# A change to a kernel

A Trainium2 kernel in raw Bass. Each change is traced through the code before it is run; then its result is given, and at the end why.

## The inputs

From the reference program:

~~~python
D_MODEL = 1024
BATCH = 1
SEQ = 512
DEPTH = 4
DEC_BATCH = 8
DEC_SEQ = 4
PAST_LEN = 1024
PAGE_SIZE = 128
N_MIXERS = 3
N_A = (DEPTH + 2) // 3
N_B = (DEPTH + 1) // 3
N_C = DEPTH // 3
DN_ALPHA = (2.0 * DEPTH) ** 0.25
DN_BETA = (8.0 * DEPTH) ** -0.25
EPS = 1e-5
CONV_W = 4
LRU_W = D_MODEL
LRU_BLOCKS = 16
LRU_BS = LRU_W // LRU_BLOCKS
LRU_C = 8.0
ATT_HEADS = 8
ATT_DH = D_MODEL // (2 * ATT_HEADS)
ATT_W = ATT_HEADS * 2 * ATT_DH
Q_BLOCK = 128
SSD_INNER = 2 * D_MODEL
SSD_HEADDIM = 64
SSD_HEADS = SSD_INNER // SSD_HEADDIM
SSD_GROUPS = 8
SSD_HPG = SSD_HEADS // SSD_GROUPS
SSD_STATE = 128
SSD_CONV_DIM = SSD_INNER + 2 * SSD_GROUPS * SSD_STATE
SSD_PROJ = SSD_INNER + SSD_CONV_DIM + SSD_HEADS
SSD_CHUNK = 128
POOL_NUM, POOL_DEN = 5, 4
kernel_name = 'hybrid_rglru_diffattn_ssd_decode_step'
~~~

The reference program's inputs, by name, type and shape:

~~~text
x_prompt: float32 [1, 512, 1024]
x_sample: float32 [8, 4, 1024]
cache_k: float32 [1, 80, 128, 8, 2, 64]
cache_v: float32 [1, 80, 128, 8, 128]
page_table: int32 [8, 8]
state_lru_conv: float32 [2, 8, 3, 1024]
state_lru_h: float32 [2, 8, 1024]
state_ssd_conv: float32 [1, 8, 3, 4096]
state_ssd_h: float32 [1, 8, 32, 64, 128]
ln_g: float32 [4, 1024]
ln_b: float32 [4, 1024]
a_in_w: float32 [2, 1024, 2048]
a_conv_w: float32 [2, 4, 1024]
a_conv_b: float32 [2, 1024]
a_gate_r_w: float32 [2, 16, 64, 64]
a_gate_r_b: float32 [2, 1024]
a_gate_i_w: float32 [2, 16, 64, 64]
a_gate_i_b: float32 [2, 1024]
a_lambda: float32 [2, 1024]
a_out_w: float32 [2, 1024, 1024]
b_in_w: float32 [1, 1024, 4096]
b_lambda: float32 [1, 4, 64]
b_subln_w: float32 [1, 128]
b_out_w: float32 [1, 1024, 1024]
c_in_w: float32 [1, 1024, 6176]
c_conv_w: float32 [1, 4, 4096]
c_conv_b: float32 [1, 4096]
c_dt_bias: float32 [1, 32]
c_a_log: float32 [1, 32]
c_d: float32 [1, 32]
c_norm_w: float32 [1, 2048]
c_out_w: float32 [1, 2048, 1024]
~~~

## The kernel

This version passes the check below. Parts that the changes do not touch are left out, as marked.

~~~python
import itertools
import math
from contextlib import ExitStack, contextmanager
import concourse.bass as bass
from concourse import mybir
F32 = mybir.dt.float32
F32R = mybir.dt.float32r
I32 = mybir.dt.int32
ALU = mybir.AluOpType
ACT = mybir.ActivationFunctionType
AX = mybir.AxisListType
P = 128
D = 1024
KT = D // P
SEQ, NB, DT = 512, 8, 4
NS = NB * DT
T = SEQ + NS
# ... lines 18 to 23 left out
HALF = SEQ // 2
# ... lines 25 to 29 left out
HEADS, DH = 8, 64
PAGES, PAGE = 8, 128
GROUPS, HPG, HD, STATE = 8, 4, 64, 128
# ... lines 33 to 41 left out
LOW_TILES = 2
SLOT_A = [0, 128]
USE_A = [0, 120]
SLOT_B = USE_B = 24
SLOT_C = USE_C = 64
class Chain:
    def __init__(self, eng, sem):
        self.eng, self.sem, self.count = eng, sem, 0
    def __call__(self, instruction):
        instruction.then_inc(self.sem, 1)
        self.count += 1
        self.eng.wait_ge(self.sem, self.count)
# ... lines 54 to 70 left out
    k.gh, k.gl = k.g[:, 0:KT, :], k.g[:, KT:2 * KT, :]
# ... lines 72 to 74 left out
    k.wh = [sb(f"w_high{j}", [P, KT, P], F32R) for j in range(2)]
    k.wl = [sb(f"w_low{j}", [P, KT, P], F32R) for j in range(2)]
# ... lines 77 to 84 left out
    k.proj = ps("proj", [P, 2, 512])
    k.proj_lo = ps("proj_lo", [P, 512])
# ... lines 87 to 103 left out
    k.sem = {}
    for name in names:
        k.sem[name] = ctx.enter_context(nc.semaphore(name))
    return k
def load_slot(sp, k, s, par, rows):
    sp.wait_ge(k.sem["w_lo"], s)
    sp.dma_start(k.raw[par][:], rows.rearrange("(k p) n -> p k n", p=P)).then_inc(k.sem[f"w_landed{par}"], 16)
def split_high(act, k, s, half, par):
    act.wait_ge(k.sem[f"w_landed{par}"], 16 * half + 16)
    act.wait_ge(k.sem["pe_slot"], s)
    act.activation(k.wh[par][:], k.raw[par][:], ACT.Copy).then_inc(k.sem["w_hi"], 1)
def split_low(pool, k, s, par):
    pool.wait_ge(k.sem["w_hi"], s + 1)
    pool.wait_ge(k.sem["pe_slot"], s)
    for c in range(0, KT, LOW_TILES):
        tiles = slice(c, c + LOW_TILES)
        step = pool.tensor_tensor(k.wl[par][:, tiles, :], k.raw[par][:, tiles, :], k.wh[par][:, tiles, :], ALU.subtract)
    step.then_inc(k.sem["w_lo"], 1)
# ... lines 122 to 127 left out
def multiply_slot(pe, k, s, par, use, use_half, upar, mh, ml, between=None):
    pe.wait_ge(k.sem["w_lo"], s + 2)
    pe.wait_ge(k.sem[f"p_evac{upar}"], use_half)
    for cols, out in ((slice(HALF, T), k.proj[:, upar, 0:T - HALF]), (slice(0, HALF), k.proj_lo[:, 0:HALF])):
        if cols.start == 0:
            if between:
                between(mm)
            pe.wait_ge(k.sem["s_evac"], use)
# ... lines 136 to 138 left out
    mm.then_inc(k.sem["pe_slot"], 1)
def multiply_as_made(pe, k, s, use, mh, ml, made, steps):
    pe.wait_ge(k.sem["w_lo"], s + 2)
    pe.wait_ge(k.sem["p_evac0"], use // 2)
    pe.wait_ge(k.sem["s_evac"], use)
    for count, tiles in steps:
        pe.wait_ge(k.sem[made], count)
        for cols, out in ((slice(HALF, T), k.proj[:, 0, 0:T - HALF]), (slice(0, HALF), k.proj_lo[:, 0:HALF])):
            for i in tiles:
                for n, (w, m) in enumerate(((k.wh, mh), (k.wh, ml), (k.wl, mh))):
                    mm = pe.matmul(out, w[0][:, i, :], m[:, i, cols],
                                   start=i == 0 and n == 0, stop=i == KT - 1 and n == 2)
    mm.then_inc(k.sem["pe_slot"], 1)
def multiply_new_x(pe, k, s, use, layer):
    multiply_as_made(pe, k, s, use, k.xh, k.xl, "x_tile", [(KT * (layer - 1) + i + 1, (i,)) for i in range(KT)])
def await_slot(eng, k, s):
    eng.wait_ge(k.sem["pe_slot"], s + 2)
# ... lines 156 to 168 left out
        cols = slice(q * D, (q + 1) * D)
# ... lines 170 to 180 left out
        for at, n, src in parts:
# ... lines 182 to 185 left out
def prologue_pool(pool, k, chain):
    sem = k.sem
    for t, v in ((k.ident, 0.0), (k.tri, 1.0), (k.ones_d, 1.0 / D), (k.eps, EPS), (k.gw, 0.0), (k.u, 0.0)):
# ... lines 189 to 191 left out
    pool.affine_select(out=k.tri[:], in_=k.tri[:], compare_op=ALU.is_ge, fill=0.0,
                       base=0, pattern=[[1, P]], channel_multiplier=-1).then_inc(sem["consts"], 1)
    split_low(pool, k, 0, 0)
def prologue_tensor(pe, k, a):
    sem = k.sem
    pe.wait_ge(sem["consts"], 1)
    landed = [0, 0]
    for j, (_, _, n, parts) in enumerate(row_jobs(a)):
# ... lines 200 to 208 left out
def prologue_vector(dve, k, a, chain):
    sem = k.sem
    dve.wait_ge(sem["consts"], 1)
    for j, (kind, c, n, _) in enumerate(row_jobs(a)):
# ... lines 213 to 218 left out
        if j == CH - 1:
            dve.wait_ge(sem["x_split"], 1)
            dve.tensor_tensor(k.xl[:], k.xT[:], k.xh[:], ALU.subtract).then_inc(sem["x_ready"], 1)
# ... lines 222 to 227 left out
    for j in range(2):
        for n, factor in enumerate((4.0, -4.0, -8.0)):
# ... lines 230 to 248 left out
def prologue_scalar(act, k, a):
    split_high(act, k, 0, 0, 0)
# ... lines 251 to 253 left out
def a_sync(sp, k, a, o, j, nxt):
    s0, sem = SLOT_A[j], k.sem
    g_w = [a["a_gate_r_w"][j], a["a_gate_i_w"][j]]
    def gates(i, block):
        sp.wait_ge(sem["gates_done"], 8 * j + i)
        for n in range(2):
            for h in range(2):
                sp.dma_start(k.gw[h * 64:h * 64 + 64, n, h * 64:h * 64 + 64],
                             g_w[n][bass.ds(block[h], 1), :, :].rearrange("o a b -> (o a) b")).then_inc(sem["gw_landed"], 16)
    sp.wait_ge(sem["consts"], 1 + j)
    if 3 * j == k.last:
        for n, v in enumerate((a["ln_g"], a["ln_b"])):
            sp.dma_start(k.ygb[:, n, :], v[k.last:k.last + 1, :].broadcast_to([P, D])).then_inc(sem["y_params"], 16)
    for i in range(0, KT - 1):
        cols = [i * P + P + D, i * P + P]
        block = [2 * i, 2 * i + 1]
# ... lines 270 to 277 stand in the diff
        if nxt:
            load_slot(sp, k, s0 + 24 + h, h, nxt[h])
ROOTS = {1: (0, 1), 3: (2, 3), 5: (4, 5), 6: (6,), 7: (7,)}
ROOT_OF = {i: n for n, tiles in enumerate(ROOTS.values()) for i in tiles}
def a_tensor(pe, k, j):
    s0, u0, sem = SLOT_A[j], USE_A[j], k.sem
    def gates(i):
# ... lines 285 to 288 left out
        for g in range(2):
            pe.matmul(k.s[:, g, :], k.gw[:, g, :], k.cx[:, 0:SEQ], start=True, stop=True)
        for g in range(2):
            mm = pe.matmul(k.r[:, 0, g * NS:g * NS + NS], k.gw[:, g, :], k.cx[:, SEQ:T], start=True, stop=True)
        mm.then_inc(sem["gates_done"], 1)
    if j == 0:
        pe.wait_ge(sem["x_ready"], 1)
    for i in range(KT):
        if i == 0 and j:
            multiply_new_x(pe, k, s0, u0, 3)
        else:
            multiply_slot(pe, k, s0 + 2 * i, 0, u0 + 2 * i, u0 // 2 + i, 0, k.xh, k.xl,
# ... lines 301 to 314 stand in the diff
    def split(at):
        split_high(act, k, s0 + at, (s0 + at) // 2, at % 2)
    def row(i):
        n = KT * j + i
# ... lines 319 to 321 left out
        bank = k.proj[:, 0]
        act.activation(k.u[:, HIST:HIST + HALF], k.proj_lo[:, 0:HALF], ACT.Copy).then_inc(sem["s_evac"], 1)
        act.activation(k.u[:, HIST + HALF:SROW], bank[:, 0:SEQ - HALF], ACT.Copy)
        act.activation(k.u_s[:, :, HIST:WIN], bank[:, SEQ - HALF:T - HALF].rearrange("p (b t) -> p b t", b=NB),
                       ACT.Copy).then_inc(sem["p_evac0"], 1)
    def first_tap(i):
        act.wait_ge(sem["p_evac0"], u0 // 2 + i + 1)
# ... lines 329 to 331 left out
    def gate(i):
        n = KT * j + i
        await_slot(act, k, s0 + 2 * i + 1)
        act.wait_ge(sem["s_evac"], u0 + 2 * i)
        act.activation(k.tg[:, HALF:T], k.proj[:, 1, 0:T - HALF], ACT.Tanh, scale=0.5)
        act.activation(k.tg[:, 0:HALF], k.proj_lo[:, 0:HALF], ACT.Tanh, scale=0.5).then_inc(sem["tg_ready"], 1)
# ... lines 338 to 360 left out
    def roots(i):
        tiles = ROOTS[i]
        act.wait_ge(sem["q_in"], KT * j + i + 1)
        if KT * j + tiles[-1] > 1:
            act.wait_ge(sem["a_scan"], KT * j + tiles[-1] - 1)
        which = slice(tiles[0] % 2, tiles[-1] % 2 + 1)
        act.activation(k.rt[:, which, :], k.q[:, which, :], ACT.Sqrt, scale=0.25).then_inc(sem["rt_ready"], 1)
    def high(i):
        n = KT * j + i
        act.wait_ge(sem["a_scan"], n + 1)
        act.activation(k.gh[:, i, :], k.hg[i % 2][:], ACT.Copy).then_inc(sem["a_high"], 1)
    if j == 0:
# ... lines 373 to 381 stand in the diff
        if i < KT:
            row(i)
            split(2 * i + 2)
            first_tap(i)
# ... lines 386 to 392 left out
    high(KT - 2)
    high(KT - 1)
    out_scalar(act, k, s0 + 16, 3 * j, ahead=2)
    ln_scalar(act, k, 3 * j)
def a_vector(dve, k, j, chain):
    s0, u0, sem = SLOT_A[j], USE_A[j], k.sem
    first = slice(SEQ, T, DT)
    def inputs(i):
        n = KT * j + i
        dve.wait_ge(sem["ti_ready"], n + 1)
        dve.wait_ge(sem["conv_done"], n + 1)
        dve.scalar_tensor_tensor(k.gi[i % 2][:], k.ti[:], 1.0, k.cx[:], ALU.add, ALU.mult).then_inc(sem["gi_ready"], 1)
        dve.wait_ge(sem["t_ready"], n + 1)
        if i >= 2:
            dve.wait_ge(sem["rt_ready"], len(ROOTS) * j + ROOT_OF[i - 2] + 1)
        elif j:
            dve.wait_ge(sem["rt_ready"], len(ROOTS) * j)
        dve.scalar_tensor_tensor(k.q[:, i % 2, :], k.a2[:], 1.0, k.t[:], ALU.add, ALU.mult).then_inc(sem["q_in"], 1)
    def convolution(i):
        n, par = KT * j + i, k.par_a[j]
        dve.wait_ge(sem["a_row"], n + 1)
        dve.wait_ge(sem["gates_done"], n)
        for tap in (1, 2):
            chain(dve.scalar_tensor_tensor(k.conv[:], k.u[:, tap:tap + CW], par[:, i, tap:tap + 1], k.conv[:], ALU.mult, ALU.add))
        dve.scalar_tensor_tensor(k.cx[:, 0:SEQ], k.u[:, HIST:SROW], par[:, i, 3:4], k.conv[:, 0:SEQ], ALU.mult, ALU.add)
        dve.scalar_tensor_tensor(k.cx[:, SEQ:T].rearrange("p (b t) -> p b t", b=NB), k.u_s[:, :, HIST:WIN], par[:, i, 3:4],
                                 k.conv_s[:, :, 0:DT], ALU.mult, ALU.add).then_inc(sem["conv_done"], 1)
    def gate(i):
        sg = k.sg[i % 3]
        dve.wait_ge(sem["tg_ready"], KT * j + i + 1)
        dve.scalar_tensor_tensor(sg[:, 0:HALF], k.tg[:, 0:HALF], 1.0, k.proj_lo[:, 0:HALF], ALU.add, ALU.mult).then_inc(sem["s_evac"], 1)
        dve.scalar_tensor_tensor(sg[:, HALF:T], k.tg[:, HALF:T], 1.0, k.proj[:, 1, 0:T - HALF], ALU.add, ALU.mult).then_inc(sem["p_evac1"], 1)
    def low(i):
        n = KT * j + i
        dve.wait_ge(sem["a_high"], n + 1)
        dve.tensor_tensor(k.gl[:, i, :], k.hg[i % 2][:], k.gh[:, i, :], ALU.subtract).then_inc(sem["a_rest"], 1)
    def scan(i, following):
        n = KT * j + i
        a, gi, h = k.a[i % 2], k.gi[i % 2], k.h
        dve.wait_ge(sem["al_ready"], n + 1)
        dve.tensor_tensor(k.h0a[:], a[:, first], k.par_a[j][:, i, 32:40], ALU.mult).then_inc(sem["a_first"], 1)
        dve.wait_ge(sem["rt_ready"], len(ROOTS) * j + ROOT_OF[i] + 1)
        dve.wait_ge(sem["gi_ready"], n + 1)
        dve.tensor_tensor(gi[:], gi[:], k.rt[:, i % 2, :], ALU.mult).then_inc(sem["a_in"], 1)
        dve.wait_ge(sem["a_first"], n + 1)
        dve.memset(a[:, first], 0.0)
        if following < KT:
            gate(following)
        dve.wait_ge(sem["a_in"], n + 1)
        chain(dve.tensor_tensor(gi[:, first], gi[:, first], k.h0a[:], ALU.add))
        if n:
            dve.wait_ge(sem["a_scan"], n)
        chain(dve.tensor_tensor_scan(h[:], a[:], gi[:], 0.0, ALU.mult, ALU.add))
        dve.tensor_copy(k.tails[:, i, HN:AN], h[:, SEQ - 1:T:DT])
# ... lines 447 to 463 stand in the diff
        dve.wait_ge(sem["tails_out"], TAILS_OUT)
    dve.tensor_copy(k.tails_sb[0:3 * AN, 0:2 * P], k.x[0:3 * AN, 0:2 * P]).then_inc(sem["tails_read"], 1)
    dve.tensor_copy(k.tails_sb[0:2 * AN, 2 * P:3 * P], k.x[0:2 * AN, 2 * P:3 * P]).then_inc(sem["tails_read"], 1)
    out_vector(dve, k, s0 + 16, u0 + 16, 3 * j)
    ln_vector(dve, k, 3 * j, chain)
def a_pool(pool, k, j):
    s0, u0, sem = SLOT_A[j], USE_A[j], k.sem
    def low(at):
        split_low(pool, k, s0 + at, at % 2)
    def history(i):
        pool.wait_ge(sem["conv_done"], KT * j + i)
        pool.tensor_copy(k.u_s[:, :, 0:HIST], k.par_a[j][:, i, 8:32].rearrange("p (b t) -> p b t", b=NB)).then_inc(sem["a_hist"], 1)
    def tails(i):
        pool.wait_ge(sem["p_evac0"], u0 // 2 + i + 1)
        rows = k.u[:, UW - (NB + 1) * WIN:UW].rearrange("p (b t) -> p b t", t=WIN)[:, :, DT:WIN]
# ... lines 479 to 486 stand in the diff
        if i < KT - 1:
            history(i + 1)
        low(2 * i + 3)
    for at in range(2 * KT + 2, 3 * KT + (j == 0)):
        low(at)
def tails_stores(sp, k, o, j):
    sp.wait_ge(k.sem["tails_read"], 2 * j + 2)
    outputs = ((o["lru_conv_prompt"][j, 0], 0, HIST), (o["lru_conv_sample"][j].rearrange("b k d -> (b k) d"), HIST, NB * HIST),
               (o["lru_h_prompt"][j], HN, 1), (o["lru_h_sample"][j], HN + 1, NB))
    for r in range(3):
        for dst, at, rows in outputs:
            row = slice(r * AN + at, r * AN + at + rows)
# ... lines 499 to 503 left out
PAIRS, DUOS = HEADS // 2, NB // 2
def b_slot_order():
    slots = []
    for i in range(PAIRS + 1):
        if i < PAIRS:
            slots += [(i, n, kind, 2 * i + n // 3) for n, kind in enumerate((Q, K, V) * 2)]
        if i:
            slots += [(i, (6 if i < PAIRS else 4) + h, G, 2 * i - 2 + h) for h in range(2)]
    return slots
B_SLOTS = b_slot_order()
B_SLOT_AT = {(i, n): at for at, (i, n, _, _) in enumerate(B_SLOTS)}
def b_periods():
    for i in range(PAIRS + 2):
        for n in range(8 if i <= PAIRS else 4):
            yield i, n
class Period:
    def __init__(self, i, n):
        units, carry = 0 < i <= PAIRS, 1 < i
# ... lines 522 to 526 left out
        self.before = (u, n - 1) if n and units else (v, 7) if n == 0 and carry else None
# ... lines 528 to 533 left out
        self.turned = {3: (1,), 5: (2, 4), 7: (5, 6)}.get(n, ()) if i < PAIRS else ()
        self.slot = B_SLOT_AT.get((i, n))
        self.slot_before = B_SLOT_AT.get((i, n - 1) if n else (i - 1, 7))
def b_fill_order():
    order = {"s": [], "r": [], "x": []}
    for i, n in b_periods():
# ... lines 540 to 561 left out
        order["r"] += [("tokens", i, slot) for slot in p.turned]
    return {bank: {key: n for n, key in enumerate(keys)} for bank, keys in order.items()}
B_FILL = b_fill_order()
def b_may_fill(pe, k, bank, *key):
# ... lines 566 to 569 left out
    elif n:
# ... lines 571 to 580 left out
def layer_b_buffers(k):
# ... lines 582 to 587 left out
    k.qs = [k.sb(f"q_sample{h}", [P, NB, 32]) for h in range(2)]
# ... lines 589 to 594 left out
    even = k.sb("past_k_feat", [P, 2, PAGES * P])
    def keys(tiles, first):
        flat = tiles.rearrange("p (h t) n -> p h (t n)", h=2)
        return flat[:, :, first * T:first * T + PAGES * P]
    odd = keys(k.out[:], 6)
    k.kts = [[even[:], odd]] * (PAIRS - 1) + [[even[:], keys(k.xT[:, 0:4, :], 0)]]
    k.pps = k.sb("p_sample", [P, PAGES * P])
    k.ppn = k.sb("p_new", [P, NS])
    k.ws = k.sb("w_sample", [P, PAGES + 1, 4, 8])
    k.vo = k.conv[:, 0:P]
    k.kb = [k.sb(f"k_pages{h}", [P, 4, 2 * P]) for h in range(2)]
    k.vb = [k.sb(f"v_pages{n}", [P, PAGES, 2 * P]) for n in range(2)]
    k.pm, k.pl, k.st = k.sb("p_max", [P, 2]), k.sb("p_sum", [P, 2]), k.sb("s_stats", [P, 6])
    k.negq = k.conv[:, P:2 * P]
    k.qsel = k.sb("q_select", [NS, NB, 32])
# ... lines 610 to 615 left out
    k.table = k.sb("table", [1, NB * PAGES], I32)
# ... lines 617 to 619 left out
def b_sync(sp, k, a, o, nxt):
    sem, s0 = k.sem, SLOT_B
# ... lines 622 to 626 left out
    keys = a["cache_k"][0].rearrange("n t h c d -> n t (h c d)")
    values = a["cache_v"][0].rearrange("n t h d -> n t (h d)")
    def page_pair(n):
        low, high = (sp.value_load(k.table[0:1, n + g:n + g + 1], min_val=0, max_val=79) for g in range(2))
# ... lines 631 to 638 stand in the diff
            sp.reg_alu(one, both, 7, ALU.logical_shift_right)
        else:
            sp.reg_alu(one, both, PAGE - 1, ALU.bitwise_and)
        return sp.snap(one, donate=True, min_val=0, max_val=79)
# ... lines 643 to 649 left out
    def value_pages(u, d, free=None):
        for b in range(2):
            if free:
                sp.wait_ge(sem["x_done"], B_FILL["x"]["values", *free] + 1)
            for g in range(PAGES):
# ... lines 655 to 659 left out
    def stores(u):
        sp.wait_ge(sem["tok_ready"], u + 1)
        cols = slice(2 * P * u, 2 * P * u + 2 * P)
# ... lines 663 to 665 left out
    for i, n in b_periods():
        p = Period(i, n)
        if p.slot is not None:
            at = p.slot + 2
            if at < len(B_SLOTS):
# ... lines 671 to 676 stand in the diff
            value_pages(0, 0)
        if p.unit:
            u, following = p.unit[0], (p.unit[0], n + 1) if n < 7 else (p.unit[0] + 1, 0)
            if following[0] < PAIRS:
                for half in range(2):
                    key_pages(*following, half, p.unit)
        if p.valued:
            u, d = p.valued
            following = (u, d + 1) if d < DUOS - 1 else (u + 1, 0)
            if following[0] < PAIRS:
                value_pages(*following, p.valued)
        if 1 <= i <= PAIRS and n == 0:
            stores(i - 1)
    out_sync(sp, k, s0 + 32, a["b_out_w"][0], 1, 4)
    for h in range(2):
        load_slot(sp, k, s0 + 40 + h, h, nxt[h])
def b_pool(pool, k, chain):
    sem = k.sem
# ... lines 695 to 701 left out
    blocks = k.negs[:].rearrange("p (b t) -> p b t", b=NB)
    chain(pool.affine_select(out=blocks, in_=blocks, compare_op=ALU.is_ge, fill=NEG,
                             base=DT - 1, pattern=[[DT, NB], [0, DT]], channel_multiplier=-1))
    sel = k.qsel[:].rearrange("p b (c t) -> p b c t", t=DT)
    chain(pool.affine_select(out=sel, in_=sel, compare_op=ALU.not_equal, fill=1.0,
                             base=0, pattern=[[-DT, NB], [0, 8], [-1, DT]], channel_multiplier=1))
# ... lines 708 to 714 left out
    b_filled(pool, k, "s", "duo", PAIRS - 1, DUOS - 1)
    pool.tensor_tensor(k.xT[:, 0:6, :], k.xh[:, 0:6, :], k.xl[:, 0:6, :], ALU.add).then_inc(sem["x_back"], 1)
    pool.wait_ge(sem["b_head"], PAIRS)
    pool.tensor_tensor(k.xT[:, 6:8, :], k.xh[:, 6:8, :], k.xl[:, 6:8, :], ALU.add).then_inc(sem["x_back"], 1)
    low_parts(pool, k, SLOT_B + 34, 7)
def b_tensor(pe, k):
    sem, s0, u0 = k.sem, SLOT_B, USE_B
    pe.wait_ge(sem["b_consts"], 1)
    def slot_half(at, high):
        par = at % 2
        if high:
            cols, out = slice(HALF, T), k.proj[:, par, 0:T - HALF]
            pe.wait_ge(sem["w_lo"], s0 + at + 2)
            pe.wait_ge(sem[f"p_evac{par}"], (u0 + at) // 2)
        else:
            cols, out = slice(0, HALF), k.proj_lo[:, 0:HALF]
            pe.wait_ge(sem["s_evac"], u0 + at)
        for i in range(KT):
            for n, (w, x) in enumerate(((k.wh, k.xh), (k.wh, k.xl), (k.wl, k.xh))):
                mm = pe.matmul(out, w[par][:, i, :], x[:, i, cols], start=i == 0 and n == 0, stop=i == KT - 1 and n == 2)
        if not high:
            mm.then_inc(sem["pe_slot"], 1)
# ... lines 737 to 746 left out
    def prompt_scores(u, n):
# ... lines 748 to 752 left out
        for m in range(2):
            rows = slice(64 * m, 64 * m + 64)
# ... lines 755 to 807 left out
    def duo_values(u, d):
# ... lines 809 to 813 left out
        for g in range(PAGES + 1):
            for b in range(2):
                for h in range(2):
                    at = 64 * b + 32 * h
                    if g < PAGES:
# ... lines 819 to 832 left out
        mm = pe.matmul(k.s[:, 0, :], k.ones_d[:], k.sq[0][:, 0, 0:SEQ], start=True, stop=True)
# ... lines 834 to 836 left out
    def tokens(i, slot):
        b_may_fill(pe, k, "r", "tokens", i, slot)
        out = r_of(k, "tokens", i, slot)
        if slot < 6:
            src = (k.kf[i % 2] if slot % 3 == K else k.vf)[slot // 3]
            pe.wait_ge(sem[f"k_made{slot // 3}" if slot % 3 == K else f"v_made{slot // 3}"], i + 1)
            for g in range(QB):
                t = pe.transpose(out[:, g * P:(g + 1) * P], src[:, g * P:(g + 1) * P], k.ident[:])
        else:
# ... lines 846 to 851 stand in the diff
            duo_scores(*p.scored)
        if p.valued:
            new_weights(*p.valued)
        if p.norm:
            mean_squares(*p.norm)
        if p.unit:
            past_keys(*p.unit, 0)
        if p.slot == 0:
# ... lines 860 to 865 stand in the diff
            prompt_weights(*p.before)
        if p.unit:
            prompt_scores(*p.unit)
        if p.valued:
            duo_values(*p.valued)
        if p.out:
# ... lines 872 to 885 stand in the diff
    b_filled(eng, k, "r", "keys", u, n, q)
    if n >= 2:
        b_filled(eng, k, "s", "duo", u, n // 2 - 1)
    elif u:
# ... lines 890 to 892 left out
def b_scalar(act, k, chain):
    sem, s0, u0 = k.sem, SLOT_B, USE_B
# ... lines 895 to 899 left out
    def slot_result(at):
# ... lines 901 to 905 left out
        low, high = k.proj_lo[:, 0:HALF], k.proj[:, par, 0:T - HALF]
        if kind == G:
            act.wait_ge(sem["s_evac"], u0 + at)
            act.wait_ge(sem[f"p_evac{1 - par}"], (u0 + at - 1) // 2 + 1)
            act.activation(k.tgb[:, 0:HALF], low, ACT.Tanh, scale=0.5)
            act.activation(k.tgb[:, HALF:T], high, ACT.Tanh, scale=0.5).then_inc(sem["tgb_ready"], 1)
            return
        to = k.qf[i % 2][h] if kind == Q else k.vf[h]
        copy(to[:, 0:HALF], low).then_inc(sem["s_evac"], 1)
        copy(to[:, HALF:T], high).then_inc(sem[f"p_evac{par}"], 1)
        act.wait_ge(sem[f"p_evac{par}"], (u0 + at) // 2 + 1)
        act.wait_ge(sem["s_evac"], u0 + at + 1)
        act.sem_inc(sem[f"q_made{h}" if kind == Q else f"v_made{h}"], 1)
    def sample_queries(u):
        if u:
            b_filled(act, k, "x", "new", u - 1, DUOS - 1)
        for h in range(2):
            for m in range(2):
                lo = slice(64 * m, 64 * m + 64)
                step = copy(k.qs[h][lo, :, 4 * m:4 * m + 4], k.qf[u % 2][h][lo, SEQ:T].rearrange("p (b t) -> p b t", b=NB))
# ... lines 926 to 958 left out
    for i, n in b_periods():
# ... lines 960 to 965 left out
            sample_queries(p.unit[0])
        if p.unit:
            for q in KEYS_ACT:
                if q < 2:
# ... lines 970 to 989 stand in the diff
    dve.wait_ge(sem["b_consts"], 1)
    dve.wait_ge(sem["b_params"], 32)
    lam = k.blam[:].rearrange("p (a c d) -> p a c d", a=2, c=2)
# ... lines 993 to 1000 left out
    def slot_result(at):
        i, _, kind, head = B_SLOTS[at]
        h, par = head % 2, at % 2
        low, high = k.proj_lo[:, 0:HALF], k.proj[:, par, 0:T - HALF]
        if kind == K:
            await_slot(dve, k, s0 + at)
            to = k.kf[i % 2][h]
            dve.tensor_copy(to[:, 0:HALF], low).then_inc(sem["s_evac"], 1)
            dve.tensor_copy(to[:, HALF:T], high).then_inc(sem[f"p_evac{par}"], 1)
            dve.wait_ge(sem[f"p_evac{par}"], (u0 + at) // 2 + 1)
            dve.wait_ge(sem["s_evac"], u0 + at + 1)
            dve.sem_inc(sem[f"k_made{h}"], 1)
        if kind == G:
            dve.wait_ge(sem["tgb_ready"], head + 1)
            dve.scalar_tensor_tensor(k.gf[:, h, 0:HALF], k.tgb[:, 0:HALF], 1.0, low, ALU.add, ALU.mult).then_inc(sem["s_evac"], 1)
            dve.scalar_tensor_tensor(k.gf[:, h, HALF:T], k.tgb[:, HALF:T], 1.0, high, ALU.add, ALU.mult).then_inc(sem[f"p_evac{par}"], 1)
# ... lines 1017 to 1025 left out
    def new_weights(u, d):
        b_filled(dve, k, "x", "turn", u, d)
        dve.tensor_copy(k.ws[0:NS, PAGES], k.x[0:NS, 0:P].rearrange("p (g c) -> p g c", g=4)[:, :, 0:8]
# ... lines 1029 to 1064 left out
    def tokens(i, slot):
        if slot == 1:
            dve.wait_ge(sem["kv_out"], 64 * i)
        b_filled(dve, k, "r", "tokens", i, slot)
        x, vtok = r_of(k, "tokens", i, slot), k.vtok[i % 2]
        if slot < 6:
            to = k.ktok if slot % 3 == K else vtok
            dve.tensor_copy(to[:, 0:QB, slot // 3, :], x.rearrange("p (g d) -> p g d", g=QB)).then_inc(b_read(k, "r", "tokens", i, slot), 1)
        else:
            dve.tensor_copy(k.ktok[0:NS, QB], x[0:NS, 0:2 * P].rearrange("p (h d) -> p h d", h=2))
            dve.tensor_copy(vtok[0:NS, QB], x[0:NS, 2 * P:4 * P].rearrange("p (h d) -> p h d", h=2)
                            ).then_inc(b_read(k, "r", "tokens", i, slot), 1)
# ... lines 1077 to 1079 left out
    def normalise(u, part):
# ... lines 1081 to 1084 left out
        if part:
            heads = slice(2 * u, 2 * u + 2)
# ... lines 1087 to 1094 left out
        for x, _, _, high, _ in pieces:
            step = dve.tensor_scalar(high, x, 1.0, None, ALU.mult)
        chain(step)
        for x, _, _, high, low in pieces:
            step = dve.tensor_tensor(low, x, high, ALU.subtract)
        if part:
            step.then_inc(sem["b_head"], 1)
# ... lines 1102 to 1111 left out
        at = (i, n - 1) if n else (i - 1, 7)
# ... lines 1113 to 1229 left out
def c_sync(sp, k, a, o, nxt):
    sem, s0, w, ow = k.sem, SLOT_C, a["c_in_w"][0], a["c_out_w"][0]
    sp.wait_ge(sem["x_ready"], 3)
# ... lines 1233 to 1288 left out
def c_pool(pool, k, chain):
    sem = k.sem
    pool.wait_ge(sem["b_head"], PAIRS)
# ... lines 1292 to 1314 left out
    for at in range(1, 49):
# ... lines 1316 to 1332 left out
def c_tensor(pe, k):
    sem, s0, u0 = k.sem, SLOT_C, USE_C
    pe.wait_ge(sem["c_consts"], 1)
    def slot_part(at, high, par, upar, use, m, first=True, last=True, column=0, final=False):
        opens = high or column != 1
        if high:
            cols, out = slice(HALF, T), k.proj[:, upar, 0:T - HALF]
            pe.wait_ge(sem["w_lo"], s0 + at + 2)
            if first:
                pe.wait_ge(sem[f"p_evac{upar}"], (u0 + use) // 2)
        else:
            cols, out = slice(0, HALF), lo_of(k, column)
            if first or column == 1:
                pe.wait_ge(sem["s_evac"], u0 + (48 if first and column == 1 else use))
# ... lines 1347 to 1350 left out
        if not high:
            mm.then_inc(sem["pe_slot"], 1)
# ... lines 1353 to 1385 left out
        cols = slice(c * P, c * P + n)
# ... lines 1387 to 1533 left out
        for high in (True, False):
# ... lines 1535 to 1558 left out
def c_scalar(act, k, chain):
    sem, s0, u0 = k.sem, SLOT_C, USE_C
# ... lines 1561 to 1564 left out
    def row(g, n):
        at, par, tile = 6 * g + n, n % 2, c_tile(g, n)
# ... lines 1567 to 1569 left out
        act.activation(k.u[:, HIST:HIST + HALF], lo_of(k), ACT.Copy).then_inc(sem["s_evac"], 1)
# ... lines 1571 to 1575 left out
        at = SEQ - HALF - HIST
        act.activation(k.ctails[:, tile, :].rearrange("p (b t) -> p b t", t=HIST),
                       bank[:, at:at + (NB + 1) * DT].rearrange("p (b t) -> p b t", t=DT)[:, :, 0:HIST],
                       ACT.Copy).then_inc(sem[f"p_evac{par}"], 1)
# ... lines 1580 to 1582 left out
    def gate(g, n):
        at = 6 * g + n
# ... lines 1585 to 1587 left out
        else:
            act.wait_ge(sem["s_evac"], u0 + at)
            act.wait_ge(sem["p_evac0"], (u0 + at) // 2 + 1)
        act.activation(k.th[:, 0:HALF], lo_of(k), ACT.Tanh, scale=0.5)
        act.activation(k.th[:, HALF:T], k.proj[:, n % 2, 0:T - HALF], ACT.Tanh, scale=0.5).then_inc(sem["c_tanh"], 1)
# ... lines 1593 to 1709 left out
def c_vector(dve, k, chain):
    sem, s0, u0 = k.sem, SLOT_C, USE_C
# ... lines 1712 to 1727 left out
    def totals():
        c_filled(dve, k, "s", "totals", 0)
        low, high = (c_out(k, "s", "totals", n) for n in range(2))
# ... lines 1731 to 1735 left out
        dve.tensor_tensor(k.dec[:, QB], high[:, P:P + SSDH], k.cs[:, QB], ALU.subtract).then_inc(sem["dec_in"], 1)
        dve.wait_ge(sem["dt_made"], 1)
        chain(dve.tensor_tensor(k.dec[:], k.dec[:], k.dt[:], ALU.mult))
    def convolution(g, n):
        tile = c_tile(g, n)
        dve.wait_ge(sem["row_ready"], 4 * g + n + 1)
        for tap in (1, 2):
            chain(dve.scalar_tensor_tensor(k.conv[:], k.u[:, tap:tap + CW], k.par_c[:, tile, tap:tap + 1], k.conv[:], ALU.mult, ALU.add))
        w = k.par_c[:, tile, 3:4]
        dve.scalar_tensor_tensor(k.cc[:, 0:SEQ], k.u[:, HIST:SROW], w, k.conv[:, 0:SEQ], ALU.mult, ALU.add)
        dve.scalar_tensor_tensor(k.cc[:, SEQ:T].rearrange("p (b t) -> p b t", b=NB), k.u_s[:, :, HIST:WIN], w,
                                 k.conv_s[:, :, 0:DT], ALU.mult, ALU.add).then_inc(sem["c_conv"], 1)
# ... lines 1748 to 1752 left out
    def gate(g, n):
        dve.wait_ge(sem["c_tanh"], 6 * g + n + 1)
        sz = k.sz[g % 2][n - 4]
        dve.scalar_tensor_tensor(sz[:, 0:HALF], k.th[:, 0:HALF], 1.0, lo_of(k), ALU.add, ALU.mult).then_inc(sem["s_evac"], 1)
        dve.scalar_tensor_tensor(sz[:, HALF:T], k.th[:, HALF:T], 1.0, k.proj[:, n % 2, 0:T - HALF], ALU.add, ALU.mult).then_inc(sem[f"p_evac{n % 2}"], 1)
# ... lines 1758 to 1811 left out
    def decayed(g):
        c_was_read(dve, k, "s", "tokens", g, 2)
        c_was_read(dve, k, "r", "samples", g)
        heads = slice(HPG * g, HPG * g + HPG)
        dve.tensor_tensor(k.xdd[:].rearrange("p c (r q) -> p c r q", r=HPG), k.xtok[g % 2][:].rearrange("p c (r q) -> p c r q", r=HPG),
                          k.dec[:, :, heads].unsqueeze(3).broadcast_to([P, CH, HPG, HD]), ALU.mult)
        dve.tensor_tensor(k.bm, k.btok[:, QB:CH, :].broadcast_to([P, NB, STATE]),
                          k.blk[:, 0:NS:DT].unsqueeze(2).broadcast_to([P, NB, STATE]), ALU.mult).then_inc(sem["xdd_ready"], 1)
# ... lines 1820 to 1836 left out
    def stage(i, u, slots, units):
        for n in range(6):
# ... lines 1839 to 1844 left out
            elif n < 5:
                if units:
                    differences(u, n)
                if slots:
                    convolution(i, n - 1)
# ... lines 1850 to 1880 left out
    s, u = s0 + 48, u0 + 48
    def evacuate(m, cols):
        h, x = m % 2, k.xT[:, m, :]
        if cols.start:
            scale = dve.tensor_tensor(k.cc[:, HALF:T], k.proj[:, h, 0:T - HALF], k.rs[:, HALF:T], ALU.mult)
            scale.then_inc(sem[f"p_evac{h}"], 1)
            dve.wait_ge(sem[f"p_evac{h}"], (u + m) // 2 + 1)
        else:
            dve.tensor_tensor(k.cc[:, 0:HALF], lo_of(k, m), k.rs[:, 0:HALF], ALU.mult).then_inc(sem["s_evac"], 1)
            dve.wait_ge(sem["s_evac"], u + m + 1)
        chain(dve.scalar_tensor_tensor(x[:, cols], x[:, cols], ALPHA, k.cc[:, cols], ALU.mult, ALU.add))
    for m in range(KT):
        if m < KT - 1:
            await_slot(dve, k, s + c_out_slots().index((m, 1)))
            evacuate(m, slice(HALF, T))
            evacuate(m, slice(0, HALF))
            residual_tile(dve, k, 2, m, 2)
        else:
            dve.wait_ge(sem["out_high"], 3)
            evacuate(m, slice(HALF, T))
            centre_last(dve, k, 2, slice(HALF, T))
            await_slot(dve, k, s + 2 * KT - 1)
            evacuate(m, slice(0, HALF))
            centre_last(dve, k, 2, slice(0, HALF))
    ln_vector(dve, k, 2, chain)
def out_sync(sp, k, s, w, lo, hi):
    for i in range(lo, hi):
        col = [(2 * i + h) * P for h in range(2)]
        for h in range(2):
            load_slot(sp, k, s + 2 * i + h, h, w[:, bass.ds(col[h], P)])
SHIFT_TILES = 2
def ln_shift(pe, k, layer):
    sem = k.sem
# ... lines 1914 to 1918 left out
    elif layer == 2:
        pe.wait_ge(sem["c_rms"], 1)
        pe.wait_ge(sem["ctails_read"], 1)
    else:
# ... lines 1923 to 1929 stand in the diff
            pe.wait_ge(sem["ln_sub"], (KT + 1) * layer + m + 1)
            turn_tile(pe, k, m, range(CH))
    def between(n):
        def act(mm):
            if n == KT - 1:
                mm.then_inc(sem["out_high"], 1)
# ... lines 1936 to 1942 stand in the diff
        if 4 <= n < KT - 1:
            turn(2 * (n - 4) + 1)
def turn_tile(pe, k, m, chunks):
    if m:
# ... lines 1947 to 1953 left out
def ln_tensor(pe, k, layer):
    sem, last, each = k.sem, layer == k.last, KT * layer
    if layer == 1:
        pe.wait_ge(sem["x_read"], len(B_FILL["x"]))
    elif layer == 2:
# ... lines 1959 to 1962 left out
    def by_token(c):
        for n, t in enumerate(sums):
# ... lines 1965 to 1967 left out
            elif not last:
# ... lines 1969 to 1973 left out
    for part, chunks, cols in ((1, (2, 3, 4), slice(HALF, SEQ)), (2, (0, 1), slice(0, HALF))):
# ... lines 1975 to 1978 left out
        if not last:
# ... lines 1980 to 1983 left out
    if last:
# ... lines 1985 to 1989 left out
    at = P - NS
# ... lines 1991 to 2006 left out
def out_scalar(act, k, s, layer, ahead=1):
    last = layer == k.last
    for n in range(ahead, KT + 1):
        if n < KT or not last:
            split_high(act, k, s + n, (s + n) // 2, n % 2)
        if n == 4:
            square_tile(act, k, layer, 0)
            square_tile(act, k, layer, 1)
        if n >= 4:
            square_tile(act, k, layer, n - 2)
        if last and n >= 5:
            copy_turned(act, k, 2 * (n - 5))
            if n < KT:
                copy_turned(act, k, 2 * (n - 5) + 1)
def ln_scalar(act, k, layer):
    sem = k.sem
    for part, cols in enumerate((slice(HALF, T), slice(0, HALF))):
# ... lines 2024 to 2042 left out
def add_squares(dve, k, layer, n, m, cols):
# ... lines 2044 to 2047 left out
    first = sq[:, 0, cols] if m == 1 else acc[:, cols]
    dve.tensor_tensor(acc[:, cols], first, sq[:, m % 2, cols], ALU.add).then_inc(k.sem["ln_sqs"], 1)
def add_centred(dve, k, layer, n, m, cols):
# ... lines 2051 to 2053 left out
    first = k.xT[:, 0, cols] if m == 1 else k.xsum[:, cols]
    dve.tensor_tensor(k.xsum[:, cols], first, k.xT[:, m, cols], ALU.add).then_inc(k.sem["ln_sum"], 1)
# ... lines 2056 to 2078 left out
def out_vector(dve, k, s, u, layer):
    def evacuate(m, cols):
        h, x = m % 2, k.xT[:, m, :]
        if cols.start:
            dve.scalar_tensor_tensor(x[:, cols], x[:, cols], ALPHA, k.proj[:, h, 0:T - HALF], ALU.mult, ALU.add).then_inc(k.sem[f"p_evac{h}"], 1)
            dve.wait_ge(k.sem[f"p_evac{h}"], (u + m) // 2 + 1)
        else:
            dve.scalar_tensor_tensor(x[:, cols], x[:, cols], ALPHA, k.proj_lo[:, 0:HALF], ALU.mult, ALU.add).then_inc(k.sem["s_evac"], 1)
            dve.wait_ge(k.sem["s_evac"], u + m + 1)
# ... lines 2088 to 2100 left out
def ln_vector(dve, k, layer, chain):
    sem, last = k.sem, layer == k.last
# ... lines 2103 to 2114 left out
    def low(i):
        dve.wait_ge(sem["ln_x"], KT * layer + i + 1)
        dve.tensor_tensor(k.xl[:, i, :], k.xT[:, i, :], k.xh[:, i, :], ALU.subtract).then_inc(sem["x_tile"], 1)
# ... lines 2118 to 2139 left out
    if last:
# ... lines 2141 to 2148 left out
    for i in range(KT + 1):
# ... lines 2150 to 2153 left out
        if i:
            low(i - 1)
    dve.wait_ge(sem["x_tile"], KT * (layer + 1))
    dve.sem_inc(sem["x_ready"], 1)
# ... lines 2158 to 2163 left out
def layer_a_buffers(k):
    k.gw = k.sb("gate_w", [P, 2, P])
# ... lines 2166 to 2169 left out
    k.h0a = k.sb("h0a", [P, NB])
# ... lines 2171 to 2174 left out
def conv_buffers(k):
    k.u = k.sb("u", [P, UW])
    k.u_s = k.u[:, SROW:UW].rearrange("p (b t) -> p b t", b=NB)
    conv = k.sb("conv", [P, UW])
    k.conv_s = conv[:, SROW:UW].rearrange("p (b t) -> p b t", b=NB)
# ... lines 2180 to 2186 left out
def build(nc, a, o):
    with ExitStack() as ctx:
        k = allocate(nc, ctx)
        k.last = DEPTH - 1
# ... lines 2191 to 2200 left out
        def _(sp):
# ... lines 2202 to 2207 left out
            for name, count in (("tails_out", 2 * TAILS_OUT), ("kv_out", 256), ("ctails_out", 128), ("st_out", 256),
                                ("hp_out", 128), ("y_out", 80)):
                sp.wait_ge(k.sem[name], count)
        @block.gpsimd
        def _(pool):
            chain = Chain(pool, k.sem["chain_pool"])
            pool.sem_inc(k.sem["w_lo"], 1)
            prologue_pool(pool, k, chain)
# ... lines 2216 to 2223 stand in the diff
            pe.sem_inc(k.sem["pe_slot"], 1)
            prologue_tensor(pe, k, a)
            a_tensor(pe, k, 0)
            b_tensor(pe, k)
# ... lines 2228 to 2245 left out
INS = """x_prompt x_sample cache_k cache_v page_table state_lru_conv state_lru_h state_ssd_conv state_ssd_h
    ln_g ln_b a_in_w a_conv_w a_conv_b a_gate_r_w a_gate_r_b a_gate_i_w a_gate_i_b a_lambda a_out_w
# ... lines 2248 to 2254 left out
def kernel(**inputs):
# ... lines 2256 to 2260 left out
    for name in INS:
        arrays[f"in_{name}"] = np.ascontiguousarray(inputs[name])
# ... lines 2263 to 2269 left out
~~~

## The check

Each version is built for the chip and then run in the instruction-level simulator with its race detector on. The run must end, and the outputs must be finite and agree with the reference within bounds. A version can fail by a data race, a semaphore race, a deadlock, NaN or inf, wrong values, a read of memory that it has not written, or a refusal by the build. The simulator fills memory that was never written with NaN and refuses most reads of bytes that still belong to an earlier tile. The race detector takes semaphore waits and drains, with what follows from them, as order. Queue order serves between TensorE's matmuls and transposes, except in the row-tile case below; on another engine it does not order a compute instruction's write after an earlier compute instruction's read, whatever the distance. It also counts as data races, when nothing orders them, two engines on one PSUM bank and 32-partition quadrant, reads included; two matmuls from different row tiles of one tiling mode into one bank and quadrant; and two Pool instructions in which different Q7 cores both read or both write the same 16 partitions, the cores being counted from each operand's start partition. A wait on an engine's compute instruction covers its earlier compute instructions. Most reads of SBUF or PSUM bytes last written under another tensor's name are refused, padding included.

## Change 1, to the kernel above

~~~diff
--- before.py
+++ after.py
@@ -270,8 +270,9 @@
         for h in range(2):
             load_slot(sp, k, s0 + 2 + 2 * i + h, h, a["a_in_w"][j][:, bass.ds(cols[h], P)])
         gates(i, block)
+    out_sync(sp, k, s0 + 16, a["a_out_w"][j], 0, 1)
     gates(KT - 1, [2 * KT - 2, 2 * KT - 1])
-    out_sync(sp, k, s0 + 16, a["a_out_w"][j], 0, 2)
+    out_sync(sp, k, s0 + 16, a["a_out_w"][j], 1, 2)
     tails_stores(sp, k, o, j)
     out_sync(sp, k, s0 + 16, a["a_out_w"][j], 2, 4)
     for h in range(2):
@@ -301,14 +302,33 @@
                           (lambda mm: gates(i - 1)) if i else None)
         multiply_slot(pe, k, s0 + 2 * i + 1, 1, u0 + 2 * i + 1, u0 // 2 + i, 1, k.xh, k.xl)
     gates(KT - 1)
-    made = [(KT * j + KT - 2, range(KT - 2)), (KT * j + KT - 1, (KT - 2,)), (KT * j + KT, (KT - 1,))]
-    multiply_as_made(pe, k, s0 + 16, u0 + 16, k.gh, k.gl, "a_rest", made)
+    def out_part(n, high, tiles):
+        if high:
+            cols, out = slice(HALF, T), k.proj[:, n, 0:T - HALF]
+        else:
+            cols, out = slice(0, HALF), k.proj_lo[:, 0:HALF]
+        if 0 in tiles:
+            pe.wait_ge(sem["w_lo"], s0 + 16 + n + 2)
+            if high:
+                pe.wait_ge(sem[f"p_evac{n}"], (u0 + 16) // 2)
+            else:
+                pe.wait_ge(sem["s_evac"], u0 + 16 + n)
+        for i in tiles:
+            for m, (w, x) in enumerate(((k.wh, k.gh), (k.wh, k.gl), (k.wl, k.gh))):
+                mm = pe.matmul(out, w[n][:, i, :], x[:, i, cols], start=i == 0 and m == 0, stop=i == KT - 1 and m == 2)
+        if not high and KT - 1 in tiles:
+            mm.then_inc(sem["pe_slot"], 1)
+    for tiles in (range(KT - 2), (KT - 2,), (KT - 1,)):
+        pe.wait_ge(sem["a_rest"], KT * j + tiles[-1] + 1)
+        for n, high in ((0, True), (0, False), (1, True)):
+            out_part(n, high, tiles)
     pe.wait_ge(sem["a_tails"], KT * j + KT)
     for q in range(3):
         n = 3 if q < 2 else 2
         t = pe.transpose(k.x[0:n * AN, q * P:(q + 1) * P], k.tails[:, 3 * q:3 * q + n, :].rearrange("p i c -> p (i c)"), k.ident[:, :])
     t.then_inc(sem["tails_turned"], 1)
-    out_tensor(pe, k, s0 + 16, u0 + 16, 3 * j)
+    out_part(1, False, range(KT))
+    out_tensor(pe, k, s0 + 16, u0 + 16, 3 * j, first=2)
     ln_tensor(pe, k, 3 * j)
 def a_scalar(act, k, j, chain):
     s0, u0, sem = SLOT_A[j], USE_A[j], k.sem
@@ -373,9 +393,11 @@
         act.wait_ge(sem["rows_read"], CH + 2)
         split(1)
     for i in range(KT + 1):
+        if i == KT:
+            high(KT - 3)
         if i:
             rates(i - 1)
-        if i >= 3:
+        if 3 <= i < KT:
             high(i - 3)
         if i:
             squared_decay(i - 1)
@@ -447,17 +469,21 @@
         dve.wait_ge(sem["s_evac"], u0 + 2 * i + 2)
         dve.wait_ge(sem["p_evac1"], u0 // 2 + i + 1)
         dve.scalar_tensor_tensor(k.hg[i % 2][:], h[:], 0.5, k.sg[i % 3][:], ALU.mult, ALU.mult).then_inc(sem["a_scan"], 1)
-    for i in range(KT + 2):
-        if 1 <= i <= KT:
+    for i in range(KT):
+        if i:
             inputs(i - 1)
-        if i < KT:
-            convolution(i)
+        convolution(i)
         if i >= 3:
             low(i - 3)
         if i >= 2:
             scan(i - 2, i)
-        elif i < KT:
+        else:
             gate(i)
+    low(KT - 3)
+    scan(KT - 2, KT)
+    inputs(KT - 1)
+    low(KT - 2)
+    scan(KT - 1, KT)
     low(KT - 1)
     dve.wait_ge(sem["tails_turned"], 1 + j)
     if j:
@@ -479,8 +505,13 @@
         pool.tensor_copy(k.tails[:, i, 0:HN].rearrange("p (b t) -> p b t", t=HIST), rows).then_inc(sem["a_tails"], 1)
     if j == 0:
         pool.wait_ge(sem["rows_read"], CH + 2)
-    history(0)
-    low(1)
+        history(0)
+        low(1)
+    else:
+        low(1)
+        pool.wait_ge(sem["x_ready"], 4)
+        pool.memset(k.gw[:], 0.0).then_inc(sem["consts"], 1)
+        history(0)
     for i in range(KT):
         low(2 * i + 2)
         tails(i)
@@ -631,8 +662,9 @@
         both = sp.alloc_register(f"pages{n}")
         sp.reg_mov(both, low + high * PAGE)
         return both
-    numbers = [page_pair(n) for n in range(0, NB * PAGES, 2)]
-    uses = itertools.count()
+    numbers, uses = [], itertools.count()
+    def numbers_of(batch):
+        numbers.extend(page_pair(batch * PAGES + g) for g in range(0, PAGES, 2))
     def page_of(n, g):
         both, one = numbers[(n * PAGES + g) // 2], sp.alloc_register(f"page_used{next(uses)}")
         if g % 2:
@@ -671,6 +703,8 @@
                 load_slot(sp, k, s0 + at, at % 2, b_cols(a, at))
             else:
                 load_slot(sp, k, s0 + at, at % 2, a["b_out_w"][0][:, (at - 32) * P:(at - 31) * P])
+        if i == 0:
+            numbers_of(n)
         if i == 0 and n == 1:
             for half in range(2):
                 key_pages(0, 0, half)
@@ -846,6 +880,27 @@
             for n, src in enumerate((*k.kf[i % 2], *k.vf)):
                 t = pe.transpose(out[0:NS, n * P:(n + 1) * P], src[:, SEQ:T], k.ident[:])
         t.then_inc(sem["r_done"], 1)
+    def out_part(n, high, heads):
+        first, last = heads[0] == 0, heads[-1] == KT - 1
+        if high:
+            cols, out = slice(HALF, T), k.proj[:, n, 0:T - HALF]
+        else:
+            cols, out = slice(0, HALF), k.proj_lo[:, 0:HALF]
+        if first:
+            pe.wait_ge(sem["w_lo"], s0 + 32 + n + 2)
+            if high:
+                pe.wait_ge(sem[f"p_evac{n}"], (u0 + 32) // 2)
+            else:
+                pe.wait_ge(sem["s_evac"], u0 + 32 + n)
+            pe.wait_ge(sem["b_head"], PAIRS - 1)
+        if last:
+            pe.wait_ge(sem["b_head"], PAIRS)
+        for i in heads:
+            for j, (w, x) in enumerate(((k.wh, k.gh), (k.wh, k.gl), (k.wl, k.gh))):
+                mm = pe.matmul(out, w[n][:, i, :], x[:, i, cols], start=i == 0 and j == 0, stop=i == KT - 1 and j == 2)
+        if last and not high:
+            mm.then_inc(sem["pe_slot"], 1)
+    early, late = range(2 * PAIRS - 2), range(2 * PAIRS - 2, KT)
     for i, n in b_periods():
         p = Period(i, n)
         if p.scored:
@@ -860,6 +915,8 @@
             multiply_new_x(pe, k, s0, u0, 1)
         elif p.slot is not None:
             slot_half(p.slot, True)
+        if (i, n) == (PAIRS, 6):
+            out_part(0, True, early)
         if p.unit:
             past_keys(*p.unit, 1)
         if p.before:
@@ -872,14 +929,20 @@
             duo_output(*p.out)
         if p.slot:
             slot_half(p.slot, False)
+        if (i, n) == (PAIRS, 7):
+            out_part(0, False, early)
         if p.scored:
             past_weights(*p.scored)
         if p.before:
             prompt_output(*p.before)
         for slot in p.turned:
             tokens(i, slot)
-    multiply_as_made(pe, k, s0 + 32, u0 + 32, k.gh, k.gl, "b_head", [(PAIRS - 1, range(6)), (PAIRS, (6, 7))])
-    out_tensor(pe, k, s0 + 32, u0 + 32, 1)
+    out_part(1, True, early)
+    for high in (True, False):
+        out_part(0, high, late)
+    out_part(1, True, late)
+    out_part(1, False, range(KT))
+    out_tensor(pe, k, s0 + 32, u0 + 32, 1, first=2)
     ln_tensor(pe, k, 1)
 KEYS_ACT = (0, 2)
 def keys_copy(eng, k, u, n, q, copy):
@@ -970,20 +1033,22 @@
                     keys_copy(act, k, *p.unit, q, copy)
         if p.scored:
             duo_softmax(*p.scored)
-        if p.slot:
-            at = s0 + p.slot + 1
-            split_high(act, k, at, at // 2, at % 2)
         if p.unit:
             for q in KEYS_ACT:
                 if q >= 2:
                     keys_copy(act, k, *p.unit, q, copy)
         if p.before:
             weights_copy(*p.before)
+        if p.slot:
+            at = s0 + p.slot + 1
+            split_high(act, k, at, at // 2, at % 2)
+        if (i, n) == (PAIRS, 7):
+            split_high(act, k, s0 + 33, (s0 + 33) // 2, 1)
         if p.unit:
             prompt_softmax(*p.unit)
         if p.square:
             squares(*p.square)
-    out_scalar(act, k, s0 + 32, 1)
+    out_scalar(act, k, s0 + 32, 1, ahead=2)
     ln_scalar(act, k, 1)
 def b_vector(dve, k, chain):
     sem, s0, u0 = k.sem, SLOT_B, USE_B
@@ -1923,7 +1988,7 @@
         pe.wait_ge(sem["ti_ready"], KT * (layer // 3 + 1))
     pe.matmul(k.s[:, 0, :], k.ones_d[:], k.xsum[:, 0:SEQ], start=True, stop=True)
     pe.matmul(k.r[:, 0, 0:NS], k.ones_d[:], k.xsum[:, SEQ:T], start=True, stop=True).then_inc(sem["ln_shift"], 1)
-def out_tensor(pe, k, s, u, layer):
+def out_tensor(pe, k, s, u, layer, first=1):
     last, sem = layer == k.last, k.sem
     def turn(m):
         if last:
@@ -1936,7 +2001,7 @@
             if n >= 4:
                 turn(2 * (n - 4))
         return act
-    for n in range(1, KT):
+    for n in range(first, KT):
         multiply_slot(pe, k, s + n, n % 2, u + n, (u + n) // 2, n % 2, k.gh, k.gl, between(n))
         if n == 2:
             ln_shift(pe, k, layer)
@@ -2216,8 +2281,6 @@
             a_pool(pool, k, 0)
             b_pool(pool, k, chain)
             c_pool(pool, k, chain)
-            pool.wait_ge(k.sem["x_ready"], 4)
-            pool.memset(k.gw[:], 0.0).then_inc(k.sem["consts"], 1)
             a_pool(pool, k, 1)
         @block.tensor
         def _(pe):
~~~

### Trace

1. Hunks in order.
 - a_sync: loads of slots s0+16 and s0+17 (`raw`, `w_landed0/1`) move ahead of `gates(KT - 1)`.
 - a_tensor: `multiply_as_made` for output slot 0 becomes `out_part` over (0,high), (0,low), (1,high). Output slot 1's low half comes after the tail transposes, and `out_tensor` starts at 2. Banks proj 0, proj 1, proj_lo.
 - a_scalar: `high(KT - 3)` moves before `rates(KT - 1)`.
 - a_vector: `inputs(7)` moves after `low(5)` and `scan(6)`.
 - a_pool: for j=1, `low(1)` comes first, then the `gw` memset with its `x_ready` wait, then `history(0)`. The block-level copy of the memset is removed.
 - b_sync: page numbers are loaded per batch in periods (0,0) to (0,7).
 - b_tensor: `out_part` runs at (4,6), (4,7) and after the loop.
 - b_scalar: `split_high` moves after `weights_copy`; slot 33 is split at (4,7); `ahead=2`.
 - out_tensor gains `first`.

2. Can the earlier loads deadlock SP (j=0)? Load 17 waits `w_lo` 17. With the initial increment, that means lows 0..15. Low 15 is `low(2*6+3)` in the pool's trip i=6, after `tails(6)` and `history(7)`; the latter waits `conv_done` 7, that is convolution(6). Convolution(6) waits `gates_done` 6, so gates 0..5. Low 15 also waits `pe_slot` 15, slots 0..13. None of these needs gate weights 7, which PE uses only in `gates(KT - 1)` after slot 15. `raw[1]` is free once low 15 is counted. No cycle.

3. `out_part` in layer A, j=0, u0=0. (0,high) waits `w_lo` 18 and `p_evac0` 8; (0,low) waits `s_evac` 16; (1,high) waits `w_lo` 19 and `p_evac1` 8. The eight rows give `p_evac0` 8, the eight gates `p_evac1` 8, and both together `s_evac` 16. Gate 7 comes from `scan(5, 7)`, before low(5) raises `a_rest` to 6, so these are reachable. Low 17 is `low(2*7+3)`. It needs split 17, and since `out_scalar(..., ahead=2)` was already there, that split belongs to the loop (its line is left out). For j=1 (u0=120) the numbers become 68 and 136, the same form as the old use counts.

4. Do three open accumulation groups clear each other? The Trainium skill's PSUM page says a first matmul clears the written bits of the whole 2 KiB bank on its quadrants. `k.proj` is [P, 2, 512] in fp32, a bank per index, and `proj_lo` is a third. Each group has `start` at i=0 and never again, and the tile sets 0..5, 6, 7 cover each once. Each bank holds one group.

5. Slot 17's low half waits `s_evac` u0+17, DVE's evacuation of slot 16's low half. DVE reaches it after `tails_turned`, and those transposes stand before `out_part(1, False, ...)` in PE's stream. `pe_slot` rises at the last (0,low) group, then at slot 17's low. `split_high(18)` waits `pe_slot` 18, so `wh[0]` is overwritten only after slot 16. `between(1)` did nothing in its printed branches (n≥4, n=KT-1), and `ln_shift` still happens at n==2.

6. ACT and DVE tail in layer A. DVE's last loop trip is inputs(6), convolution(7), low(4), scan(5,7). Then come low(5), scan(6), inputs(7), low(6), scan(7), low(7). low(5) needs `a_high` 6; ACT's high(5) at i=8 needs only `a_scan` 6, from scan(5). scan(6) needs the root of tile 6. roots(6) waits `q_in` 7 (inputs 6) and `a_scan` 5. Its call line is left out, but whether in trip 7 or 8 it does not need inputs(7). roots(7) waits `q_in` 8 and `a_scan` 6; inputs(7) precedes low(6), which needs high(6) after roots(7). The chain is acyclic.

7. Could the delay of inputs(7) make it read or write wrong bytes? It reads `cx` from convolution(7), and no convolution(8) follows. It writes `gi[1]`, last read in scan(5), whose chained scan was waited on, and `q[:,1]` after the `rt_ready` wait for tile 5. `hg[1]` is written by scan(7) after low(5), with scan(6)'s chained waits in between; high(5) is covered through `a_high`. All reads and writes keep their waits.

8. Pool at j=1: low(1) is slot 129, waiting `w_hi` 130 and `pe_slot` 129. Split 129 is in left-out lines, since the printed `split(1)` is for j==0. Counting in `w_hi` forces it before split(2), which follows row(0). x_ready 4 is raised by DVE after `x_tile`, and no printed line there waits on pool. `history(0)` and the memset still follow the `x_ready` wait. `consts` reaches 2 for SP's wait in a_sync(1), and slot 129's load is expected from the preceding layer's `nxt`. No cycle in printed lines.

9. Page numbers: at (0,1) batches 0 and 1 are in `numbers`, 8 entries. `key_pages(0,0,half)` uses batch 0; `value_pages(0, 0)` covers two batches, highest index (8+7)//2 = 7. Units start at i=1, when all 32 entries exist. `pages{n}` names stay distinct with n even from 0 to 62.

10. B slot numbering: i=0 has 0..5, i=1..3 have 6..29, i=4 has 30 and 31 at n=4,5. At (4,6) PE waits `w_lo` 24+34, low 32; split 32 is ACT's at (4,5), after `weights_copy` whose PE part is also in (4,5). Load 32 is SP's at (4,4). `p_evac0` 28 = 12 + 16 covers slot 30, evacuated in (4,5). At (4,7) `s_evac` 56 covers slot 31, evacuated in (4,6).

11. Is `b_head` 3 available at (4,6)? Period i=5 has only n 0..3 and finishes the last unit, so unit 2 finishes its carried work about (4,3). Its G slots 28 and 29 are evacuated by (4,0). The exact normalise lines are left out; the margin is several periods. `gh[:,0:6]` is then final; unit 3 writes tiles 6,7, awaited by `b_head` 4.

12. Moved split in B: does `keys_copy` or `weights_copy` in period n need split at+1? PE's slot in that period uses split at, made one slot earlier; pool and SP need at+1 later. Split 33 at (4,7) waits `pe_slot` 57, slot 31 at (4,5), and load 33 issued at (4,5). Pool's `low_parts` begins at slot 34, after the `duo` wait, so low 33 comes before it. The old (1,high) position after the loop thus finds `w_lo` 59.

13. Closing of B: late parts of slot 32 then raise `pe_slot`; `out_part(1, False)` waits `s_evac` 57 from DVE's evacuation. That needs `x_back`, which pool gives after `b_head` 4, with no wait on PE's slot 33. Split 34 waits `pe_slot` 58, so `wh[0]` stays whole from (4,6) to then.

14. Weighing: nothing printed leads to a failure. The riskiest new access is the accumulation in proj bank 0 held open from (4,6) across other PE work. Its opening is closed by `pe.wait_ge(sem[f"p_evac{n}"], (u0 + 32) // 2)`, and no printed writer touches that bank before it ends. Left-out pool and normalise orderings carry the remaining risk, chiefly of deadlock. The version should pass.

Verdict before the run: it passes the check (chance of passing: 82 in 100).

### Result

The version passed the check. It also gave the right result on a Trainium2 chip.

## Why change 1 passed

A near version deadlocked:

~~~text
DeadlockException: Deadlock detected!
simulate(): machine quiescent with 45 timeline(s) still parked — deadlock:
  core 0 I-178: parked on SemWait { wait: SyncWait { sync_type: semaphore, id: 141, ant_name: Some("tails_read"), wait_mode: sem_ge_imm, wait_value: Some(2), wait_reg: None }, receive_overhead_ns: 0 }
  core 0 I-19140: parked on SemWait { wait: SyncWait { sync_type: semaphore, id: 104, ant_name: Some("pe_slot"), wait_mode: sem_ge_imm, wait_value: Some(19), wait_reg: None }, receive_overhead_ns: 8 }
[cut]
~~~

From that version to this one:

~~~diff
--- before.py
+++ after.py
@@ -323,5 +323,4 @@
         for n, high in ((0, True), (0, False), (1, True)):
             out_part(n, high, tiles)
-    out_part(1, False, range(KT))
     pe.wait_ge(sem["a_tails"], KT * j + KT)
     for q in range(3):
@@ -329,4 +328,5 @@
         t = pe.transpose(k.x[0:n * AN, q * P:(q + 1) * P], k.tails[:, 3 * q:3 * q + n, :].rearrange("p i c -> p (i c)"), k.ident[:, :])
     t.then_inc(sem["tails_turned"], 1)
+    out_part(1, False, range(KT))
     out_tensor(pe, k, s0 + 16, u0 + 16, 3 * j, first=2)
     ln_tensor(pe, k, 3 * j)
~~~

The easiest place to break is PE's order around output slot 1's low half in layer A. `out_part(1, False, range(KT))` waits, before its first matmul, at `pe.wait_ge(sem["s_evac"], u0 + 16 + n)`, which is 17 at j=0. Gates and rows give 16; the 17th is DVE's evacuation of slot 16's low half in `out_vector`. Before `out_vector`, DVE stops at `dve.wait_ge(sem["tails_turned"], 1 + j)`, and only PE's tail transposes raise that.

Here the transposes, ending in `t.then_inc(sem["tails_turned"], 1)`, stand ahead of that call, so DVE goes on, evacuates, and PE's wait is met. The deciding rule comes from the code: PE runs its waits in program order, so it may not wait for an evacuation while the transposes that release it come later in its own stream.

The near version differs only by placing the call before the transposes. PE then waits for DVE, and DVE for PE. The message fits. `tails_read` 2, awaited in `tails_stores`, needs the DVE copies that follow the `tails_turned` wait. `pe_slot` 19 needs slot 17 finished, and that needs this low half; the parked one is likely ACT's split of slot 19. The printed part names neither PE's nor DVE's wait, so that pair is read from the code.

The trace in hindsight. The forecast was right. Step 5 decided it: `s_evac` u0+17 comes from DVE, DVE gets there after `tails_turned`, and the transposes "stand before" the call. The near run confirms that cycle. Step 13 is loose in "That needs `x_back`, which pool gives after `b_head` 4": in layer B pool gives `x_back` twice, and the first, for tiles 0:6, precedes `pool.wait_ge(sem["b_head"], PAIRS)`; only the second follows it. Which one DVE awaits is not printed. Step 14 ranked the open proj bank 0 as riskiest; the passing run held that bank open and met no race or wrong value there, while the near version's failure lies elsewhere. Steps 6, 8, 11, 12 and 13 leaned on left-out calls for roots, split 129, normalise, low 33 and the `x_back` wait; the pass shows no deadlock or race there.

To carry over. When part of a slot is pulled ahead in PE's stream, find which engine raises the semaphore it waits on, and check whether that engine first waits on something PE issues only later.
